# A change to a kernel

A Trainium2 kernel in Tile. Each change is traced through the code before it is run; then its result is given, and at the end why.

## The inputs

From the reference program:

~~~python
D_MODEL = 1024
BATCH = 1
SEQ = 1024
DEPTH = 1
DEC_BATCH = 8
DEC_SEQ = 8
PAST_LEN = 8192
PAGE_SIZE = 128
D_MIX = D_MODEL
A_WIDTH = D_MIX // 2
A_HEAD = 64
A_HEADS = A_WIDTH // A_HEAD
A_DECAY_LORA = 64
A_AAA_LORA = 64
A_GATE_LORA = 128
A_SHIFT_W = 3 * A_WIDTH + A_DECAY_LORA + A_AAA_LORA + A_GATE_LORA
B_WIDTH = D_MIX - A_WIDTH
B_HEAD = 128
B_HEADS = B_WIDTH // B_HEAD
B_CONV = 4
B_QKV = 3 * B_WIDTH
B_CHUNK = 64
B_PROJ_W = B_QKV + B_WIDTH + 2 * B_HEADS
IN_W = A_SHIFT_W + B_PROJ_W
D_FF = 2816
FFN_CONV = 3
PLE_DIM = 256
DN_ALPHA = (2.0 * DEPTH) ** 0.25
DN_BETA = (8.0 * DEPTH) ** -0.25
LN_EPS = 1e-5
GN_EPS = 64e-5
RMS_EPS = 1e-6
L2_EPS = 1e-12
kernel_name = 'hybrid_rwkv7_gdn_convffn_step'
F32 = jnp.float32
_first_inputs = setup_inputs
~~~

The reference program's inputs, by name, type and shape:

~~~text
x_prompt: float32 [1, 1024, 1024]
x_sample: float32 [8, 8, 1024]
p_prompt: float32 [1, 1, 1024, 256]
p_sample: float32 [1, 8, 8, 256]
state_a_wkv: float32 [1, 8, 8, 64, 64]
state_a_shift: float32 [1, 8, 1792]
state_b_ssm: float32 [1, 8, 4, 128, 128]
state_b_conv: float32 [1, 8, 3, 1536]
state_ffn_conv: float32 [1, 8, 2, 2816]
w_in: float32 [1, 1024, 3848]
a_mu: float32 [1, 1792]
a_w0: float32 [1, 512]
a_w_w2: float32 [1, 64, 512]
a_a0: float32 [1, 512]
a_w_a2: float32 [1, 64, 512]
a_w_g2: float32 [1, 128, 512]
a_k_k: float32 [1, 512]
a_k_a: float32 [1, 512]
a_r_k: float32 [1, 512]
a_gn_g: float32 [1, 512]
a_gn_b: float32 [1, 512]
b_conv_w: float32 [1, 4, 1536]
b_a_log: float32 [1, 4]
b_dt_bias: float32 [1, 4]
b_norm_g: float32 [1, 128]
w_o: float32 [1, 1024, 1024]
ln1_g: float32 [1, 1024]
ln1_b: float32 [1, 1024]
w_up: float32 [1, 1024, 5632]
f_conv_w: float32 [1, 3, 2816]
f_conv_b: float32 [1, 2816]
w_down: float32 [1, 2816, 1024]
ln2_g: float32 [1, 1024]
ln2_b: float32 [1, 1024]
w_ple: float32 [1, 256, 1024]
ple_g: float32 [1, 1024]
w_ple_gate: float32 [1, 1024, 1024]
~~~

## The kernel

This version passes the check below. Parts that the changes do not touch are left out, as marked.

~~~python
import math
from contextlib import ExitStack, contextmanager
import numpy as np
import concourse.bass as bass
import concourse.tile as tile
from concourse import mybir
F32 = mybir.dt.float32
F32R = mybir.dt.float32r
AF = mybir.ActivationFunctionType
ALU = mybir.AluOpType
PSUM = bass.MemoryType.PSUM
DRAM = bass.MemoryType.DRAM
D = 1024
KT = 8
NFF = 22
T = 1024
TB = 512
MB = 256
NCH = 4
NT = 8
ALPHA = 2.0 ** 0.25
KAPPA = math.exp(-0.5)
# ... lines 23 to 29 stand in the diff
    c = np.zeros((128, NCST), np.float32)
    p = np.arange(128)
    s = p % 64
    t = np.arange(64)
    c[:, C_ID:C_ID + 128] = np.eye(128)
    c[:, C_BO:C_BO + 128] = (p[:, None] // 64) == (p[None] // 64)
    c[:, C_ON:C_ON + 128] = 1.0
    same = (s[:, None] // 8) == (t[None] // 8)
    strict, incl = s[:, None] < t[None], s[:, None] <= t[None]
    c[:, C_MA:C_MA + 64] = strict
# ... lines 40 to 46 stand in the diff
    c[:, C_FO:C_FO + 64] = s[:, None] == t[None]
    c[:, C_BM:C_BM + 8] = (s[:, None] // 8) == np.arange(8)[None]
    c[:, C_EP:C_EP + 7] = [1e-12, 64e-5, 1e-6, 1e-5, -0.5 * math.log(128.0), 1.0, 4e-12]
    return c
def layout(x):
    f = {k: np.ascontiguousarray(np.asarray(v)) for k, v in x.items()}
    o = {}
    o["xp"] = f["x_prompt"].reshape(T, D)
    o["xs"] = f["x_sample"].reshape(64, D)
    xa = np.concatenate([o["xp"], o["xs"]], 0)
# ... lines 57 to 75 left out
    par = np.zeros((128, NPAR), np.float32)
    def put(c, v):
        v = v.reshape(-1, 128).T
        par[:, c:c + v.shape[1]] = v
# ... lines 80 to 103 left out
OUTS = {
# ... lines 105 to 108 left out
def unlayout(r):
    fo = [4, 5, 6, 7, 0, 1, 2, 3, 8, 9, 10, 11, 12, 13]
    out = [r["yp"].reshape(1, T, D), r["ys"].reshape(8, 8, D)]
    for b, a, h, s, c, f in ((1, "pa", "ph", "pb", "pc", "pf"), (8, "na", "nh", "nb", "nc", "nf")):
# ... lines 113 to 116 left out
        out.append(r[f].reshape(128, NFF, b, 2).transpose(2, 3, 1, 0).reshape(1, b, 2, 2816))
    return tuple(np.ascontiguousarray(v) for v in out)
class Kern:
    def __init__(s, ctx, tc, I, O):
        s.tc, s.nc, s.I, s.O = tc, tc.nc, I, O
        s.cp = ctx.enter_context(tc.tile_pool(name="const", bufs=1))
        s.mp = ctx.enter_context(tc.tile_pool(name="main", bufs=1))
        s.sp = s.mp
        s.ps = ctx.enter_context(tc.tile_pool(name="ps", bufs=4, space=PSUM))
        s.dp = ctx.enter_context(tc.tile_pool(name="dram", bufs=1, space=DRAM))
# ... lines 127 to 132 stand in the diff
        return f"{t}_{s.n}"
    def tl(s, shape, tag, bufs=1, dt=F32, pool=None):
        return (pool or s.sp).tile(list(shape), dt, tag=tag, name=s.nm(tag), bufs=bufs)
    def tmp(s, *shape):
        n = int(np.prod(shape[1:]))
        assert n <= 520, shape
        t = s.tl([128, 520], "tmp", bufs=s.ntmp)
        v = t[:shape[0], :n]
        if len(shape) == 2:
            return v
        names = "abcde"[:len(shape) - 1]
        return v.rearrange(f"p ({' '.join(names)}) -> p {' '.join(names)}", **dict(zip(names, shape[1:])))
    def otmp(s, nt):
        return s.tl([128, 512], "otmp", 3)[:, :2 * nt].rearrange("p (a t) -> p a t", a=2)
    def bank(s, tag="aux"):
        return s.tl([128, 512], tag, bufs=s.nbank[tag], pool=s.ps)
# ... lines 149 to 157 stand in the diff
    def act(s, out, in_, f=AF.Copy, **kw):
        s.nc.scalar.activation(out, in_, f, **kw)
    def tt(s, out, a, b, op, eng=None):
        (eng or s.nc.vector).tensor_tensor(out, a, b, op)
    def mul(s, out, a, b, eng=None):
        s.tt(out, a, b, ALU.mult, eng)
    def add(s, out, a, b, eng=None):
        s.tt(out, a, b, ALU.add, eng)
    def stt(s, out, a, sc, b, op0=ALU.mult, op1=ALU.add):
        s.nc.vector.scalar_tensor_tensor(out, a, sc, b, op0, op1)
    def ts(s, out, a, s1, s2=None, op0=ALU.mult, op1=None, eng=None):
        if s2 is None:
            (eng or s.nc.vector).tensor_scalar(out, a, s1, None, op0)
# ... lines 171 to 180 stand in the diff
            s.act(out, in_, AF.Ln, **kw)
    def rsqrt(s, out, in_, scale, eps, post=None):
        p = out.shape[0]
        s.ln(out, in_, scale=scale, bias=s.cst[:p, eps:eps + 1])
        if post is None:
            s.act(out, out, AF.Exp, scale=-0.5)
        else:
            s.act(out, out, AF.Exp, scale=-0.5, bias=s.cst[:p, post:post + 1])
# ... lines 189 to 198 left out
    def setup(s):
        nc, I = s.nc, s.I
        s.cst = s.tl([128, NCST], "cst", pool=s.cp)
        s.par = s.tl([128, NPAR], "par", pool=s.cp)
        s.w2 = s.tl([128, 512], "w2", pool=s.cp)
# ... lines 204 to 211 left out
        s.ident = s.cst[:, C_ID:C_ID + 128]
# ... lines 213 to 228 left out
        s.zeros = s.tl([128, 128], "zeros", dt=F32R, pool=s.cp)
        s.act(s.zeros, s.cst[:, C_BM:C_BM + 1].broadcast_to([128, 128]), AF.Copy, scale=0.0)
        s.tails = [s.tl([128, 26, 3], "tail%d" % i, pool=s.cp) for i in range(3)]
        nc.gpsimd.memset(s.tails[-1], 0.0)
        s.od = [s.tl([128, KT, n], "od%d" % i, pool=s.dp) for i, n in enumerate((TB, TB, 64))]
        s.uad = s.tl([128, 14, 8, 8], "uad", pool=s.dp)
        s.ubd = s.tl([128, 12, 8, 8], "ubd", pool=s.dp)
        s.zd = s.tl([128, 4, 64], "zd", pool=s.dp)
        s.SA, s.SB = [], []
        s.uq = nc.scalar
# ... lines 239 to 247 stand in the diff
            nc.gpsimd.memset(s.SA[g], 0.0)
            nc.gpsimd.memset(s.SB[g], 0.0)
    def hcol(s, c):
        c = P_KA + 4 - P_W0 if c == P_NG else c - P_W0
        return s.hpar[:, c:c + 1]
# ... lines 253 to 259 stand in the diff
        return x[k // 2][:, 0, k % 2, :], x[k // 2][:, 1, k % 2, :]
    def hilo(s):
        v = s.tl([128, D], "X", 3, dt=F32R, pool=s.c0)
        return v[:, :TB], v[:, TB:]
    def ubuf(s):
        return s.tl([128, TB], "u", 2) if s.late else s.st()
    def hraw(s):
        return s.tl([128, TB], "hraw", 3) if s.late else s.wraw()
    def st(s, n=TB):
        return s.tl([128, TB + 4], "st", 4, pool=s.mp)[:, :n]
    def load_x(s, src, more=None):
# ... lines 271 to 293 left out
    def wchunk(s, src, to=None):
# ... lines 295 to 321 left out
    def proj_pair(s, x, xs, wsrc):
        acc = [s.bank("acc") for _ in range(2)]
        sacc = s.sbank() if xs is not None else None
        for k0 in range(0, KT, 2):
            hi, lo = s.wchunk(wsrc[:, k0:k0 + 2, :].rearrange("p k c -> p (k c)"))
            for k in range(k0, k0 + 2):
                st, sp = k == 0, k == KT - 1
                c0 = (k - k0) * 256
# ... lines 330 to 349 left out
        nc, I = s.nc, s.I
# ... lines 351 to 356 left out
        s.bad[tb] = s.store_gates(acc[2], [(0, TB), (32, TB)])
# ... lines 358 to 410 left out
    def gate_rows(s, bad, n, seg, cmask, mlen):
        nc = s.nc
        b, a, u, v, nb, nbe = (s.tmp(4, n) for _ in range(6))
        nc.sync.dma_start(b, bad[0])
        nc.sync.dma_start(a, bad[1])
        s.act(u, b, AF.Exp, scale=-1.0)
        s.ts(u, u, 1.0, op0=ALU.add)
        beta = b
        nc.vector.reciprocal(beta, u)
        s.ts(a, a, s.par[0:4, P_DT:P_DT + 1], op0=ALU.add)
        s.act(u, a, AF.Abs)
        s.act(u, u, AF.Exp, scale=-1.0)
        s.ln(u, u, bias=s.cst[0:4, EP_1:EP_1 + 1])
        s.stt(v, a, 0.0, u, ALU.max, ALU.add)
        s.ts(a, v, s.eal[0:4])
        G = v
        for c in range(0, n, mlen):
            nc.vector.tensor_tensor_scan(G[:, c:c + mlen], s.cst[0:4, cmask:cmask + mlen], a[:, c:c + mlen],
                                         0.0, ALU.mult, ALU.add)
        eG = a
        s.act(eG, G, AF.Exp)
        Gs = G.rearrange("p (c t) -> p c t", t=seg)
        us = u.rearrange("p (c t) -> p c t", t=seg)
        s.tt(us, Gs[:, :, seg - 1:seg].broadcast_to(list(Gs.shape)), Gs, ALU.subtract)
        s.act(u, u, AF.Exp)
        s.ts(nb, beta, -1.0)
        s.mul(nbe, nb, eG)
        s.ts(beta, beta, 0.5)
        np_ = max(n // 128, 1)
        m = min(n, 128)
        q = s.bank()
        for i in range(np_):
            for j, r in enumerate((G, beta, nbe, u)):
                s.tr(q[:m, i * 16 + j * 4:i * 16 + j * 4 + 4], r[:, i * m:(i + 1) * m])
        tm = s.tl([128, 4, 4, 4], "tm", 2)
        s.act(tm[:m, :np_].rearrange("p a b c -> p (a b c)"), q[:m, :16 * np_])
        d = s.tl([3, 4, n], s.nm("gd"), pool=s.dp)
        for j, r in enumerate((nb, eG, G)):
            nc.sync.dma_start(d[j], r)
        return tm, d
    def a_shift(s, U, f0, nt, out=None):
# ... lines 452 to 475 stand in the diff
        s.ts(Lw, Lw, 1.0, op0=ALU.add)
        return Lw, Aa
    def a_prep(s, XW, gates, Uk, Ur, Uv, norms, g, nt, seg, cmask, nch):
        nc = s.nc
        ns = nt // seg
        w = 2 * nt
        Xk = s.a_shift(Uk, 2 * g, nt)
        k2 = s.tmp(128, 2, nt)
        for j in range(2):
            s.act(k2[:, j, :], Xk[:, j, :], AF.Square, scale=s.col(P_KK + 2 * g + j))
# ... lines 486 to 489 left out
        Xv = s.a_shift(Uv, 8 + 2 * g, nt)
# ... lines 491 to 499 left out
        s.act(PI, k2, AF.Exp, scale=0.5 * KAPPA)
        PC = s.tl([128, 2, 8], "PC", 2)[:, :, :ns]
        nc.vector.tensor_copy(PC, P[:, :, :, seg])
        AR = s.tl([128, 2 * nch * 128], "AR", 2).rearrange("p (a c s t) -> p a c s t", a=2, c=nch, s=2)
        BK = s.tl([128, 2 * nch * 128], "BK").rearrange("p (a c s t) -> p a c s t", a=2, c=nch, s=2)
# ... lines 505 to 519 left out
        def half(x, e):
            return x[64 * e:64 * e + 64].rearrange("p a (c t) -> p (a c) t", t=64)
        def slot(e, i):
            return BK[64 * e:64 * e + 64, :, :, i, :].rearrange("p a c t -> p (a c) t")
        for e in range(2):
            s.mul(slot(e, e), half(Xk, e), half(PI, e))
        s.stt(PI, Aa, 1.0, PI, ALU.add, ALU.mult)
        for e in range(2):
            s.stt(slot(e, 1 - e), half(nk, e), -0.5, half(PI, e), ALU.mult, ALU.mult)
        for j in range(2):
            s.stt(Xr[:, j, :], Xr[:, j, :], s.col(P_RK + 2 * g + j), Xk[:, j, :], ALU.mult, ALU.mult)
        BO = s.tl([128, 512], "BO", 2)[:, :w].rearrange("p (a t) -> p a t", a=2)
# ... lines 532 to 538 stand in the diff
        st["room"] = MG.rearrange("p e c a t -> p e (c a t)")[:, :, 256:]
        MG = MG[:, :, :nch]
        BT = s.tl([128, NCH, 2, 128], "BT", 2)[:, :nch]
        UV = s.tl([128, 2, NCH, 2, 64], "UV", 2)[:, :, :nch]
        cc = min(nch, 2)
        n = 2 * cc
# ... lines 545 to 555 stand in the diff
        for c0 in range(0, nch, 2):
            b = s.bank()
            for i in range(n):
# ... lines 559 to 571 stand in the diff
        while gens:
            gens = [g for g in gens if next(g, True) is None]
    def a_solve(s, st, c, R):
        UV = st["UV"]
        b = s.sbank()
# ... lines 577 to 583 stand in the diff
    def a_step(s, st, c, O):
        MG, UV, AR, BT, PC, g = (st[k] for k in ("MG", "UV", "AR", "BT", "PC", "g"))
        S = s.SA[g]
        b = s.sbank()
        s.zero(b[:, :128])
        for k in range(2):
            for p in range(2):
                for e in range(2):
                    r, q = 64 * e, 64 * (1 - e)
                    o = b[q:q + 64, p * 64:(p + 1) * 64]
                    if k == 0:
                        s.mm(o, AR[r:r + 64, p, c, 0, :], S[r:r + 64, p, :], False, False)
                    else:
                        s.mm(o, MG[r:r + 64, e, c, p, 0:64], UV[r:r + 64, e, c, p, :], False, p == 1)
        R = s.tl([128, 2, 64], "RA", 2)
        s.act(R.rearrange("p a v -> p (a v)"), b[:, :128])
        yield
# ... lines 601 to 627 stand in the diff
        s.stt(X, t, 1.0, X, ALU.add, ALU.mult)
    def b_conv(s, U, f0, nt, X):
        q = U.shape[2]
        L = U.shape[3] - 3
        for j in range(2):
            xv = X[:, j, :].rearrange("p (q t) -> p q t", q=q)
            c = P_CW + (f0 + j) * 4
            s.act(xv, U[:, j, :, 0:L], AF.Identity, scale=s.col(c))
# ... lines 636 to 639 left out
    def norms(s, todo):
        for w, x, out, eps, post in todo:
            b = s.bank()[:, :2 * x.shape[2]]
            s.mm(b, w, x)
            s.ln(flat(out), b, w is todo[0][0], bias=s.cst[:, eps:eps + 1])
        for w, x, out, eps, post in todo:
            s.act(out, out, AF.Exp, scale=-0.5, bias=0.0 if post is None else s.cst[:, post:post + 1])
    def b_keys(s, Uk, Uq, g, nt):
        out, norms = [], []
        for U, f0, tag, post in ((Uk, 0, "KN", None), (Uq, 4, "QE", EP_Q)):
            X = s.b_conv(U, f0 + 2 * g, nt, s.tl([128, 512], tag, 2)[:, :2 * nt].rearrange("p (a t) -> p a t", a=2))
            Q = s.tmp(128, 2, nt)
            s.act(Q, X, AF.Square)
# ... lines 653 to 762 stand in the diff
        w = 2 * nt
        C, Q, R = (s.otmp(nt) for _ in range(3))
        b = s.bank()[:, :w]
        s.mm(b, s.bones, OA)
        s.stt(flat(C), b, -1.0 / 64, flat(OA))
        s.act(flat(Q), flat(C), AF.Square)
        s.act(R, OB, AF.Square)
        b = s.bank()[:, :w]
        s.mm(b, s.bones, Q)
        s.ln(flat(Q), b, scale=1.0 / 64, bias=s.cst[:, EP_GN:EP_GN + 1])
        b = s.bank()[:, :w]
        s.mm(b, s.ones, R)
        s.ln(flat(R), b, False, scale=1.0 / 128, bias=s.cst[:, EP_RMS:EP_RMS + 1])
        s.act(Q, Q, AF.Exp, scale=-0.5)
        s.act(R, R, AF.Exp, scale=-0.5)
# ... lines 778 to 783 left out
        for j in range(2):
            p = 2 * g + j
            s.mm(b[:, j * nt:(j + 1) * nt], s.g2[:, p * 128:(p + 1) * 128], SG)
        s.mul(flat(C), flat(C), b[:, :w])
        s.nc.sync.dma_start(da, C)
        Z = s.otmp(nt)
        s.nc.sync.dma_start(Z, zsrc)
        s.silu2(Z, Q)
        s.stt(flat(R), flat(OB), s.hcol(P_NG), flat(R), ALU.mult, ALU.mult)
# ... lines 793 to 808 stand in the diff
        N, Y, tmp = s.iN, s.iY, s.it
        DD = s.DD[0]
        s.DD = s.DD[::-1]
        for h, y, t in s.systems(sa, sb):
            s.uq.dma_start(dT[:, h * nh + y:h * nh + y + t.shape[1], :], t)
        n = 4 * ns
        for k in range(4):
            s.uq.dma_start(N[k * ns:(k + 1) * ns], dT[16 * k:16 * k + 16, :ns, 16 * k:16 * k + 16].rearrange("r y t -> y r t"))
        nc.vector.tensor_copy(Y[:n], N[:n])
        for j in range(1, 15):
            m = 15 - j
            y = Y[:n, 0:j]
            t = tmp[:n, :j * m].rearrange("p (c i) -> p c i", c=j)
            s.mul(t, N[:n, j:j + 1, j + 1:].broadcast_to([n, j, m]), y[:, :, j:j + 1].broadcast_to([n, j, m]))
            s.add(y[:, :, j + 1:], y[:, :, j + 1:], t)
# ... lines 824 to 833 stand in the diff
            for h in range(2):
                for q in range(2):
                    s.uq.dma_start(DT[64 * h + 32 * q:64 * h + 32 * q + 16],
# ... lines 837 to 892 stand in the diff
        XW = s.XW[half]
        UA = [s.halo_load(raw, n, tb, half, g, 1, f0) for n, f0 in (("k", 0), ("r", 4), ("v", 8))]
        UB = [s.halo_load(raw, n, tb, half, g, 3, f0) for n, f0 in (("k2", 14), ("q2", 18))]
        keys, norms = s.b_keys(*UB, g, MB)
        sa = s.a_prep(XW, lambda: s.a_gates(XW, g, MB), *UA, norms, g, MB, 64, C_SM, NCH)
        for X, Q in keys:
# ... lines 899 to 905 stand in the diff
        return sa, sb, Z
    def scan(s, tb, half, g, st):
        sa, sb, Z = st
# ... lines 909 to 916 stand in the diff
        d = s.od[tb]
        ts = slice(half * MB, (half + 1) * MB)
        s.out(sa, sb, o, Z[0][Z[1]][:, :, Z[2]], d[:, 2 * g:2 * g + 2, ts], d[:, 4 + 2 * g:6 + 2 * g, ts])
    def sample_load(s, d, st, halo):
        nc = s.nc
        a = s.tmp(128, 2, 8, 8 + halo)
        t = s.tmp(128, 2, 8 * (8 + halo))
# ... lines 924 to 932 left out
    def sample_prep(s, g):
        nc, I, O = s.nc, s.I, s.O
        if g == 0:
            s.rows[2] = s.gate_rows(s.bad[2], 64, 8, C_SS, 64)
            U = s.sample_load(s.uad[:, 12:14], I["ssh"][:, 12:14].unsqueeze(3), 1)
            s.sample_last(O["nh"][:, 12:14], U, 1)
            s.XW[2] = s.a_lora(U, 64)
        UA = []
# ... lines 941 to 944 left out
        UB = []
        for f0 in (0, 4):
            f = slice(f0 + 2 * g, f0 + 2 * g + 2)
            UB.append(s.sample_load(s.ubd[:, f], I["sc"][:, f], 3))
            s.sample_last(O["nc"][:, f], UB[-1], 3)
        keys, norms = s.b_keys(*UB, g, 64)
        sa = s.a_prep(s.XW[2], lambda: s.a_gates(s.XW[2], g, 64), *UA, norms, g, 64, 8, C_SS, 1)
        for X, Q in keys:
            s.mul(X, X, Q)
        s.a_gram(sa, C_MS)
# ... lines 955 to 961 stand in the diff
        return sa, sb, Z
    def spread(s, room, srcs):
        for i in range(2):
            v = room[:, i, 32 * i:32 * i + 544].rearrange("p (e x) -> p e x", e=4)
            for j, src in enumerate(srcs):
                s.nc.vector.tensor_copy(v[:, :, 64 * j:64 * j + 8],
                                        src[:, 32 * i:32 * i + 32].rearrange("p (e t) -> p e t", e=4))
        return lambda e: room[:, e // 4, e % 4 * 128:e % 4 * 128 + 128]
    def sample_scan(s, g, st):
        nc, I, O = s.nc, s.I, s.O
        sa, sb, Z = st
        bm = s.cst[:, C_BM:C_BM + 8]
        AR, MG, UV, BT, PC = (sa[k] for k in ("AR", "MG", "UV", "BT", "PC"))
# ... lines 975 to 1005 left out
        OA = s.tl([128, 2, MB], "OA").rearrange("p a t -> p (a t)")[:, :128].rearrange("p (a t) -> p a t", a=2)
        s.add(OA, b[:, :128].rearrange("p (a t) -> p a t", a=2), RO[:, :, 1].rearrange("p a b t -> p a (b t)"))
        for p in range(2):
            b = s.sbank()
            for e in range(2):
                X = s.tmp(128, 8, 64)
# ... lines 1012 to 1017 left out
        KN, QE, M, KD, GL = (sb[k] for k in ("KN", "QE", "MB", "KD", "GL"))
# ... lines 1019 to 1022 left out
        room = sa["room"]
# ... lines 1024 to 1031 left out
        U = s.b_solve(sb, 0, s.b_rhs(sb, 0, b))
# ... lines 1033 to 1037 left out
        OB = s.tl([128, 2, MB], "OB").rearrange("p a t -> p (a t)")[:, :128].rearrange("p (a t) -> p a t", a=2)
        s.act(OB, b[:, :128].rearrange("p (a t) -> p a t", a=2))
        for h in range(2):
            for i in range(2):
                Si = S0[h][i]
                s.mul(Si, Si, GL[:, h, 4 * i:4 * i + 4].unsqueeze(2).broadcast_to([128, 4, 128]))
                X = s.tmp(128, 4, 128)
# ... lines 1045 to 1051 left out
    def sample_out(s, g, st, o):
        sa, sb, Z = st
        s.out(sa, sb, o, Z, s.od[2][:, 2 * g:2 * g + 2], s.od[2][:, 4 + 2 * g:6 + 2 * g])
    def states_out(s):
# ... lines 1056 to 1059 left out
        last = s.tmp(128, 14)
# ... lines 1061 to 1118 left out
    def affine(s, xs, i, halves=(0, 1)):
        for h in halves:
            g, b = s.lnrow(i, h), s.lnrow(i + 1, h)
            for x in xs:
                m = x.shape[0]
                xv = x[:, h * 512:(h + 1) * 512]
                s.mul(xv, xv, g[:m])
                s.add(xv, xv, b[:m])
    def transposed(s, xs, i, c0, x, tag, dst=None):
# ... lines 1128 to 1164 left out
    def ple(s):
        nc, I = s.nc, s.I
        for tb in range(3):
# ... lines 1168 to 1179 left out
            for h in range(2):
                hs = slice(h * 512, h * 512 + 512)
# ... lines 1182 to 1199 left out
    def dense_first(s, n, act, w, res, dst, norm=None):
        nc = s.nc
        gb = []
        for h in range(2):
            hs = slice(h * 512, h * 512 + 512)
# ... lines 1205 to 1216 left out
    def norm_first(s, src, dst, i, x):
        nc = s.nc
        for p in range(2):
            X = [s.tl([128, D], "X", 3, pool=s.c0) for _ in range(2)]
            rows = [slice((2 * p + t) * 128, (2 * p + t + 1) * 128) for t in range(2)]
# ... lines 1222 to 1237 left out
        s.act(t, h, AF.Tanh, scale=0.5)
# ... lines 1239 to 1241 left out
    def ffn_first(s, x):
        ft = s.tl([128, NFF, 2], "ftail1", pool=s.cp)
        for f in range(NFF):
            acc, _ = s.proj_pair(x, None, s.I["w_up"][f])
# ... lines 1246 to 1258 left out
    def wo_second(s):
        nc, I = s.nc, s.I
        X = [s.tl([128, D], "X2", 5) for _ in range(4)]
        XS = s.tl([128, D], "X2", 5)[:64]
# ... lines 1263 to 1270 left out
        W = []
        for h in range(2):
            hs = slice(h * 512, h * 512 + 512)
# ... lines 1274 to 1286 left out
        nc, I = s.nc, s.I
# ... lines 1288 to 1344 left out
    def gate(s, tb, halves, alt, x, X, xs=None, XS=None):
        nc, I, O = s.nc, s.I, s.O
        W = []
        for h in halves:
            hs = slice(h * 512, h * 512 + 512)
# ... lines 1350 to 1367 left out
    def run(s):
        nc, I = s.nc, s.I
# ... lines 1370 to 1382 left out
        with s.tc.tile_pool(name="c0", bufs=1) as c0:
            s.c0 = c0
            with s.tc.tile_pool(name="mix", bufs=1) as p:
# ... lines 1386 to 1425 left out
            with s.tc.tile_pool(name="rest", bufs=1) as p:
# ... lines 1427 to 1435 left out
                with s.fill():
                    X1, XS = s.wo_second()
# ... lines 1438 to 1465 left out
def kernel(**inputs):
# ... lines 1467 to 1470 left out
    I = {k: nc.dram_tensor(k, v.shape, mybir.dt.from_np(v.dtype), kind="ExternalInput").ap()
         for k, v in arrays.items()}
    O = {k: nc.dram_tensor("out_" + k, v, F32, kind="ExternalOutput").ap() for k, v in OUTS.items()}
# ... lines 1474 to 1477 left out
~~~

## The check

Each version is built for the chip and then run in the instruction-level simulator with its race detector on. The run must end, and the outputs must be finite and agree with the reference within bounds. A version can fail by a data race, a semaphore race, a deadlock, NaN or inf, wrong values, a read of memory that it has not written, or a refusal by the build. The simulator fills memory that was never written with NaN and refuses most reads of bytes that still belong to an earlier tile. Tile gives a tile its slot at its first write; tiles of one tag take their slots in the order in which the code first writes them, while other ready work may be reordered; a deadlock over slots is found when the kernel is built.

## Change 1, to the kernel above

~~~diff
--- before.py
+++ after.py
@@ -23,7 +23,8 @@
 P_MU, P_W0, P_A0, P_KK, P_KA, P_RK, P_GNG, P_GNB = 0, 14, 18, 22, 26, 30, 34, 38
 P_CW, P_NG, P_FW, P_FB, P_AL, P_DT, P_LN, NPAR = 42, 90, 91, 157, 179, 180, 181, 213
 C_ID, C_BO, C_ON, C_MA, C_MS, C_NG, C_NS, C_SM, C_SS, C_FO, C_BM, C_EP, NCST = (
-    0, 128, 256, 384, 512, 640, 704, 768, 1024, 1088, 1152, 1160, 1167)
+    0, 128, 256, 384, 512, 640, 768, 832, 1088, 1152, 1216, 1224, 1231)
+LB = 128
 EP_L2, EP_GN, EP_RMS, EP_LN, EP_Q, EP_1, EP_L2X4 = range(C_EP, C_EP + 7)
 GROUPS = [(n, g) for g in range(2) for n in ("k", "r", "v", "k2", "q2", "v2", "z")]
 def constants():
@@ -40,7 +41,7 @@
     c[:, C_MA + 64:C_MA + 128] = incl
     c[:, C_MS:C_MS + 64] = strict & same
     c[:, C_MS + 64:C_MS + 128] = incl & same
-    c[:, C_NG:C_NG + 64] = np.where(incl, 0.0, -1e30)
+    c[:, C_NG:C_NG + LB] = np.where(p[:, None] <= np.arange(LB)[None], 0.0, -1e30)
     c[:, C_NS:C_NS + 64] = np.where(incl & same, 0.0, -1e30)
     c[:, C_SM:C_SM + 256] = np.arange(256)[None] % 64 != 0
     c[:, C_SS:C_SS + 64] = t[None] % 8 != 0
@@ -127,6 +128,8 @@
         s.bad, s.raw, s.rows, s.XW = {}, {}, {}, {}
         s.nbank = {"acc": 4, "aux": 2, "scan": 2}
         s.n = 0
+        s.row = None
+        s.nosync = mybir.DependencyInfo(mybir.DependencyClass.NoSync, mybir.DependencyReason.DATA)
         s.fillp = 1000000
     def nm(s, t):
         s.n += 1
@@ -149,9 +152,20 @@
     def sbank(s):
         return s.bank("scan")
     def mm(s, out, lhsT, rhs, start=True, stop=True):
-        s.nc.tensor.matmul(out, lhsT=lhsT, rhs=rhs, start=start, stop=stop)
+        i = s.nc.tensor.matmul(out, lhsT=lhsT, rhs=rhs, start=start, stop=stop)
+        if s.row is not None:
+            if s.row:
+                s.tc.add_manual_dep(i.ins, s.row[-1], s.nosync, reason="order")
+            s.row.append(i.ins.name)
+    @contextmanager
+    def inrow(s):
+        s.row = []
+        yield
+        s.row = None
     def zero(s, out):
-        s.mm(out, s.zeros[:, :out.shape[0]], s.zeros[:, :out.shape[1]], True, False)
+        n = out.shape[1] // 128
+        z = s.zeros.unsqueeze(1).broadcast_to([128, n, 128])
+        s.mm(out.rearrange("p (n t) -> p n t", n=n), s.zeros[:, :out.shape[0]], z, True, False)
     def tr(s, out, in_):
         k = in_.shape[0]
         s.nc.tensor.transpose(out, in_, s.ident[:k, :k])
@@ -171,10 +185,9 @@
         else:
             (eng or s.nc.vector).tensor_scalar(out, a, s1, s2, op0, op1)
     def lnset(s):
-        dep = mybir.DependencyInfo(mybir.DependencyClass.NoSync, mybir.DependencyReason.DATA)
         last = s.nc.cur_bb.bb.instructions[-1]
         i = s.nc.scalar.preload_act_table_set("natural_log_exp_and_others")
-        s.tc.add_manual_dep(i.ins, last.name, dep, reason="table set")
+        s.tc.add_manual_dep(i.ins, last.name, s.nosync, reason="table set")
         return s.tc.issue_after(i.ins)
     def ln(s, out, in_, first=True, **kw):
         with s.lnset() if first else ExitStack():
@@ -239,9 +252,10 @@
         s.iN = s.tl([96, 16, 16], "iN")
         s.iY = s.tl([96, 16, 16], "iY")
         s.it = s.tl([96, 56], "it")
-        s.DD = [s.tl([128, 12, 64], "DD%d" % i) for i in range(2)]
+        s.DD = [(s.tl([128, 8, 64], "DA%d" % i), s.tl([128, 4, LB], "DB%d" % i)) for i in range(2)]
         for t in s.DD:
-            nc.gpsimd.memset(t, 0.0)
+            for u in t:
+                nc.gpsimd.memset(u, 0.0)
         for g in range(2):
             s.SA.append(s.tl([128, 2, 64], "SA%d" % g, 2))
             s.SB.append(s.tl([128, 2, 128], "SB%d" % g, 2))
@@ -253,7 +267,7 @@
     def col(s, c, n=1):
         return s.par[:, c:c + n]
     def wraw(s):
-        return s.tl([128, 512], "wraw", 6, pool=s.mp)
+        return s.tl([128, 512], "wraw", 4, pool=s.mp)
     def xtiles(s):
         return [s.tl([128, 2, 2, TB], "x", 4, dt=F32R, pool=s.mp) for _ in range(KT // 2)]
     def xk(s, x, k):
@@ -452,24 +466,25 @@
         X = s.tmp(128, 2, nt) if out is None else out
         q = U.shape[2]
         for j in range(2):
-            xv = X[:, j, :].rearrange("p (q t) -> p q t", q=q)
+            xv = (X[j] if out else X[:, j, :]).rearrange("p (q t) -> p q t", q=q)
             s.act(xv, U[:, j, :, :-1], AF.Identity, scale=s.col(P_MU + f0 + j))
             s.stt(xv, U[:, j, :, 1:], s.omu[:, f0 + j:f0 + j + 1], xv)
         return X
     def a_lora(s, U, nt):
-        XW = s.tl([128, 2, MB], "xw", 2).rearrange("p a t -> p (a t)")[:, :2 * nt].rearrange("p (a t) -> p a t", a=2)
+        XW = s.tl([128, MB], "xw", 2)[:, :nt], s.tl([128, MB], "SG", 2)[:, :nt]
         s.a_shift(U, 12, nt, XW)
-        s.act(XW[0:64, 0, :], XW[0:64, 0, :], AF.Tanh)
-        s.act(XW[:, 1, :], XW[:, 1, :], AF.Tanh, scale=0.5)
-        s.ts(XW[:, 1, :], XW[:, 1, :], 0.5, 0.5, ALU.mult, ALU.add)
+        s.act(XW[0][0:64], XW[0][0:64], AF.Tanh)
+        s.act(XW[1], XW[1], AF.Tanh, scale=0.5)
+        s.ts(XW[1], XW[1], 0.5, 0.5, ALU.mult, ALU.add)
         return XW
     def a_gates(s, XW, g, nt):
         Lw, Aa = s.tmp(128, 2, nt), s.tmp(128, 2, nt)
         bs = [s.bank() for _ in range(2)]
-        for j in range(2):
-            p = 2 * g + j
-            for b, r0 in zip(bs, (0, 64)):
-                s.mm(b[:, j * nt:(j + 1) * nt], s.w2[r0:r0 + 64, p * 128:(p + 1) * 128], XW[r0:r0 + 64, 0, :])
+        with s.inrow():
+            for j in range(2):
+                p = 2 * g + j
+                for b, r0 in zip(bs, (0, 64)):
+                    s.mm(b[:, j * nt:(j + 1) * nt], s.w2[r0:r0 + 64, p * 128:(p + 1) * 128], XW[0][r0:r0 + 64])
         for b, dst, pc in zip(bs, (Lw, Aa), (P_W0, P_A0)):
             for j in range(2):
                 s.act(dst[:, j, :], b[:, j * nt:(j + 1) * nt], AF.Tanh, scale=0.5, bias=s.hcol(pc + 2 * g + j))
@@ -532,7 +547,7 @@
         b = s.bank()
         s.mm(b[:, :w], s.bones, Xr)
         s.mul(flat(BO), b[:, :w], flat(Xv))
-        return dict(SG=XW[:, 1, :], PC=PC, AR=AR, BK=BK, Xv=Xv, BO=BO, nch=nch, nt=nt, seg=seg, g=g)
+        return dict(SG=XW[1], PC=PC, AR=AR, BK=BK, Xv=Xv, BO=BO, nch=nch, nt=nt, seg=seg, g=g)
     def a_gram(s, st, cm):
         nch, AR, BK, Xv = st["nch"], st["AR"], st["BK"], st["Xv"]
         MG = s.tl([128, 2, NCH, 2, 128], "MG", 2)
@@ -545,11 +560,12 @@
         mask = s.cst[:, cm:cm + 128].unsqueeze(1).broadcast_to([128, n, 128])
         for c0 in range(0, nch, 2):
             bs = [s.bank() for _ in range(2)]
-            for i in range(n):
-                c, p = c0 + i // 2, i % 2
-                for e, b in enumerate(bs):
-                    r = 64 * e
-                    s.mm(b[:, i * 128:(i + 1) * 128], BK[r:r + 64, p, c, :, :], AR[r:r + 64, p, c, :, :])
+            with s.inrow():
+                for i in range(n):
+                    c, p = c0 + i // 2, i % 2
+                    for e, b in enumerate(bs):
+                        r = 64 * e
+                        s.mm(b[:, i * 128:(i + 1) * 128], BK[r:r + 64, p, c, :, :], AR[r:r + 64, p, c, :, :])
             for e, b in enumerate(bs):
                 s.mul(MG[:, e, c0:c0 + cc].rearrange("p c h t -> p (c h) t"),
                       b[:, :n * 128].rearrange("p (h t) -> p h t", h=n), mask)
@@ -559,13 +575,15 @@
                 c, p = c0 + i // 2, i % 2
                 s.tr(b[:, i * 128:(i + 1) * 128], BK[:, p, c, :, :].rearrange("p s t -> p (s t)"))
             s.act(BT[:, c0:c0 + cc].rearrange("p c a t -> p (c a t)"), b[:, :n * 128])
-            b = s.bank()
-            for i in range(n):
-                c, p = c0 + i // 2, i % 2
-                s.tr(b[:64, i * 128:(i + 1) * 128], Xv[:, p, c * 64:(c + 1) * 64])
-            b = b[:64, :n * 128].rearrange("p (a e v) -> p a e v", a=n, e=2)
-            for e in range(2):
-                s.act(UV[64 * e:64 * e + 64, e, c0:c0 + cc].rearrange("p c a v -> p (c a) v"), b[:, :, e, :])
+        b = s.bank()
+        nq = nch // cc
+        for i in range(2 * nq):
+            q, p = i // 2, i % 2
+            s.tr(b[:64 * cc, i * 128:(i + 1) * 128], Xv[:, p, q * 64 * cc:(q + 1) * 64 * cc])
+        b = b[:, :nq * 256].rearrange("p (q a e v) -> p q a e v", q=nq, a=2, e=2)
+        for e in range(2):
+            for i in range(cc):
+                s.act(UV[64 * e:64 * e + 64, e, i::cc], b[64 * i:64 * i + 64, :, :, e, :])
         st.update(MG=MG, BT=BT, UV=UV)
     def together(s, *gens):
         gens = list(gens)
@@ -577,7 +595,7 @@
         for p in range(2):
             for e in range(2):
                 r = 64 * (1 - e)
-                s.mm(b[r:r + 64, p * 64:(p + 1) * 64], st["DD"][r:r + 64, 2 * c + p, :], R[r:r + 64, p, :])
+                s.mm(b[r:r + 64, p * 64:(p + 1) * 64], st["DD"][0][r:r + 64, 2 * c + p, :], R[r:r + 64, p, :])
         for e in range(2):
             r = 64 * (1 - e)
             s.act(UV[r:r + 64, e, c].rearrange("p a v -> p (a v)"), b[r:r + 64, :128])
@@ -601,27 +619,23 @@
         s.a_solve(st, c, R)
         yield
         b = s.sbank()
-        for p in range(2):
-            for e in range(2):
-                r = 64 * e
-                s.mm(b[r:r + 64, p * 64:(p + 1) * 64], BT[:, c, p, r:r + 64], UV[:, e, c, p, :])
+        s.zero(b[:, :256])
+        for k in range(3):
+            for p in range(2):
+                for e in range(2):
+                    r = 64 * e
+                    o = b[r:r + 64, 128 + p * 64:192 + p * 64]
+                    if k == 0:
+                        s.mm(b[r:r + 64, p * 64:(p + 1) * 64], BT[:, c, p, r:r + 64], UV[:, e, c, p, :], False, False)
+                    elif k == 1:
+                        s.mm(o, UV[:, e, c, p, :], MG[:, e, c, p, 64:128], False, False)
+                    else:
+                        s.mm(o, S[r:r + 64, p, :], AR[r:r + 64, p, c, 1, :], False, p == 1)
         N = s.tl([128, 2, 64], "SA%d" % g, 2)
         s.add(N, S, b[:, :128].rearrange("p (a v) -> p a v", a=2))
         s.mul(N, N, PC[:, :, c:c + 1].broadcast_to([128, 2, 64]))
         s.SA[g] = N
-        yield
-        b = s.sbank()
-        s.zero(b[:, :128])
-        for k in range(2):
-            for p in range(2):
-                for e in range(2):
-                    r = 64 * e
-                    o = b[r:r + 64, p * 64:(p + 1) * 64]
-                    if k == 0:
-                        s.mm(o, S[r:r + 64, p, :], AR[r:r + 64, p, c, 1, :], False, False)
-                    else:
-                        s.mm(o, UV[:, e, c, p, :], MG[:, e, c, p, 64:128], False, p == 1)
-        s.act(O[:, :, c * 64:(c + 1) * 64], b[:, :128].rearrange("p (a t) -> p a t", a=2))
+        s.act(O[:, :, c * 64:(c + 1) * 64], b[:, 128:256].rearrange("p (a t) -> p a t", a=2))
     def silu2(s, X, t=None):
         t = s.tmp(*X.shape) if t is None else t
         s.act(t, X, AF.Tanh, scale=0.5)
@@ -653,110 +667,100 @@
             out.append((X, Q))
             norms.append((s.ones, Q, Q, EP_L2X4, post))
         return out, norms
-    def b_prep(s, keys, Uv, rows, g, t0, nt, seg, nch):
+    def b_prep(s, keys, Uv, rows, g, t0, nt, seg, L):
         nc = s.nc
+        nq = nt // L
         tm, gd = rows
         Xv = s.b_conv(Uv, 8 + 2 * g, nt, s.tmp(128, 2, nt))
         (KN, _), (QE, _) = keys
-        KQ = s.tl([128, 2 * nch * 128], "BK").rearrange("p (a c s t) -> p a c s t", a=2, c=nch, s=2)
+        KQ = s.tl([128, 4 * nt], "BK").rearrange("p (a c s t) -> p a c s t", a=2, c=nq, s=2)
         EG = s.tmp(128, 2, nt)
         NB = s.tmp(128, 2, nt)
         nc.sync.dma_start(NB, gd[0:1, 2 * g:2 * g + 2, t0:t0 + nt].broadcast_to([128, 2, nt]))
         nc.sync.dma_start(EG, gd[1:2, 2 * g:2 * g + 2, t0:t0 + nt].broadcast_to([128, 2, nt]))
-        s.mul(KQ[:, :, :, 0, :], KN.rearrange("p a (c t) -> p a c t", t=64), NB.rearrange("p a (c t) -> p a c t", t=64))
-        s.act(KQ[:, :, :, 1, :], QE.rearrange("p a (c t) -> p a c t", t=64))
+        s.mul(KQ[:, :, :, 0, :], KN.rearrange("p a (c t) -> p a c t", t=L), NB.rearrange("p a (c t) -> p a c t", t=L))
+        s.act(KQ[:, :, :, 1, :], QE.rearrange("p a (c t) -> p a c t", t=L))
         s.mul(QE, QE, EG)
         GL = s.tl([128, 2, 8], "GL", 2)[:, :, :nt // seg]
         nc.vector.tensor_copy(GL, EG[:, :, seg - 1::seg])
-        return dict(KN=KN, QE=QE, KQ=KQ, Xv=Xv, GL=GL, tm=tm, gd=gd, t0=t0, nt=nt, seg=seg, nch=nch, g=g)
+        return dict(KN=KN, QE=QE, KQ=KQ, Xv=Xv, GL=GL, tm=tm, gd=gd, t0=t0, nt=nt, seg=seg, L=L, nq=nq, g=g)
     def b_gram(s, st, cn):
         nc = s.nc
-        KN, KQ, Xv, tm, gd, t0, nch, nt, g = (st[k] for k in ("KN", "KQ", "Xv", "tm", "gd", "t0", "nch", "nt", "g"))
-        npr = max(nch // 2, 1)
-        par = min(nch, 2)
-        m = 64 * par
+        KN, KQ, Xv, tm, gd, t0, m, nq, g = (st[k] for k in ("KN", "KQ", "Xv", "tm", "gd", "t0", "L", "nq", "g"))
         q0 = t0 // 128
-        n = 2 * npr
+        n = 2 * nq
         hs = slice(2 * g, 2 * g + 2)
-        M = s.tl([128, 2, 2, 2, 64], "MB", 2)[:, :npr]
-        KD = s.tl([128, 2, 256], "KD", 2)[:, :npr]
-        VB = s.tl([128, 2, 256], "VB", 2)[:, :npr]
-        E = s.tmp(128, 2, 2, 64)[:, :npr]
-        for i in range(par):
-            for q in range(npr):
-                c = 2 * q + i
-                nc.sync.dma_start(E[64 * i:64 * i + 64, q],
-                                  gd[2:3, hs, t0 + c * 64:t0 + c * 64 + 64].broadcast_to([64, 2, 64]))
-        for q in range(npr):
+        M = s.tl([128, 2, 2, 2, LB], "MB", 2)[:, :nq, :, :, :m]
+        KD = s.tl([128, 2, 256], "KD", 2)[:, :nq]
+        VB = s.tl([128, 2, 256], "VB", 2)[:, :nq]
+        E = s.tmp(128, nq, 2, m)
+        for q in range(nq):
+            nc.sync.dma_start(E[:m, q], gd[2:3, hs, t0 + q * m:t0 + (q + 1) * m].broadcast_to([m, 2, m]))
+        for q in range(nq):
             for h in range(2):
-                s.stt(E[:m, q, h, :], E[:m, q, h, :], tm[:m, q0 + q, 0, 2 * g + h:2 * g + h + 1], s.cst[:m, cn:cn + 64],
+                s.stt(E[:m, q, h, :], E[:m, q, h, :], tm[:m, q0 + q, 0, 2 * g + h:2 * g + h + 1], s.cst[:m, cn:cn + m],
                       ALU.subtract, ALU.add)
         Ef = E[:m].rearrange("p q h t -> p (q h) t")
         s.act(Ef, Ef, AF.Exp)
-        b = s.bank()
-        for q in range(npr):
-            for i in range(par):
-                c = 2 * q + i
+        for q in range(nq):
+            b = s.bank()
+            for h in range(2):
+                s.mm(b[:m, h * 2 * m:(h + 1) * 2 * m], KN[:, h, q * m:(q + 1) * m], KQ[:, h, q, :, :])
+            s.mul(M[:m, q], b[:m, :4 * m].rearrange("p (h s t) -> p h s t", h=2, s=2),
+                  E[:m, q].unsqueeze(2).broadcast_to([m, 2, 2, m]))
+        for src, dst, kind in ((KN, KD, 3), (Xv, VB, 1)):
+            b = s.bank()
+            for q in range(nq):
                 for h in range(2):
                     j = 2 * q + h
-                    s.mm(b[64 * i:64 * i + 64, j * 128:(j + 1) * 128], KN[:, h, c * 64:(c + 1) * 64], KQ[:, h, c, :, :])
-        s.mul(M[:m].rearrange("p q h s t -> p (q h) s t"), b[:m, :n * 128].rearrange("p (h s t) -> p h s t", h=n, s=2),
-              Ef.unsqueeze(2).broadcast_to([m, n, 2, 64]))
-        for src, dst, kind in ((KN, KD, 3), (Xv, VB, 1)):
-            b = s.bank()
-            for q in range(npr):
-                for h in range(2):
-                    j = 2 * q + h
-                    s.tr(b[:m, j * 128:(j + 1) * 128], src[:, h, q * 128:q * 128 + m])
-            s.mul(dst[:m].rearrange("p q (h d) -> p q h d", h=2), b[:m, :n * 128].rearrange("p (q h d) -> p q h d", q=npr, h=2),
-                  tm[:m, q0:q0 + npr, kind, hs].unsqueeze(3).broadcast_to([m, npr, 2, 128]))
+                    s.tr(b[:m, j * 128:(j + 1) * 128], src[:, h, q * m:(q + 1) * m])
+            s.mul(dst[:m].rearrange("p q (h d) -> p q h d", h=2), b[:m, :n * 128].rearrange("p (q h d) -> p q h d", q=nq, h=2),
+                  tm[:m, q0:q0 + nq, kind, hs].unsqueeze(3).broadcast_to([m, nq, 2, 128]))
         st.update(MB=M, KD=KD, VB=VB)
-    def b_rhs(s, st, c, b):
-        q, r, g = c // 2, 64 * (c % 2), st["g"]
+    def b_rhs(s, st, q, b):
+        m, g = st["L"], st["g"]
         tm, q0 = st["tm"], st["t0"] // 128
-        R = s.tl([128, 256], "RB", 2)
-        for h in range(2):
-            s.stt(R[r:r + 64, h * 128:(h + 1) * 128], b[r:r + 64, h * 128:(h + 1) * 128],
-                  tm[r:r + 64, q0 + q, 2, 2 * g + h:2 * g + h + 1], st["VB"][r:r + 64, q, h * 128:(h + 1) * 128])
+        R = s.tl([128, 256], "RB")
+        for h in range(2):
+            hc = slice(h * 128, (h + 1) * 128)
+            s.stt(R[:m, hc], b[:m, hc], tm[:m, q0 + q, 2, 2 * g + h:2 * g + h + 1], st["VB"][:m, q, hc])
         return R
-    def b_solve(s, st, c, R):
-        q, r = c // 2, 64 * (c % 2)
-        b = s.sbank()
-        for h in range(2):
-            s.mm(b[r:r + 64, h * 128:(h + 1) * 128], st["DD"][r:r + 64, st["b0"] + 2 * q + h, :],
-                 R[r:r + 64, h * 128:(h + 1) * 128])
-        U = s.tl([128, 256], "UB", 2)
-        s.act(U[r:r + 64], b[r:r + 64, :256])
+    def b_solve(s, st, q, R):
+        m = st["L"]
+        b = s.sbank()
+        for h in range(2):
+            s.mm(b[:m, h * 128:(h + 1) * 128], st["DD"][1][:m, 2 * q + h, :m], R[:m, h * 128:(h + 1) * 128])
+        U = s.tl([128, 256], "UB")
+        s.act(U[:m], b[:m, :256])
         return U
-    def b_step(s, st, c, O):
-        KN, QE, M, KD, GL, g = (st[k] for k in ("KN", "QE", "MB", "KD", "GL", "g"))
-        q, r = c // 2, 64 * (c % 2)
+    def b_step(s, st, q, O):
+        KN, QE, M, KD, GL, L, g = (st[k] for k in ("KN", "QE", "MB", "KD", "GL", "L", "g"))
         S = s.SB[g]
-        b = s.sbank()
-        for h in range(2):
-            s.mm(b[r:r + 64, h * 128:(h + 1) * 128], KN[:, h, c * 64:(c + 1) * 64], S[:, h, :])
-        R = s.b_rhs(st, c, b)
+        ts = slice(q * L, (q + 1) * L)
+        b = s.sbank()
+        for h in range(2):
+            s.mm(b[:, h * 128:(h + 1) * 128], KN[:, h, ts], S[:, h, :])
+        R = s.b_rhs(st, q, b)
         yield
-        U = s.b_solve(st, c, R)
         yield
-        b = s.sbank()
-        for h in range(2):
-            s.mm(b[:, h * 128:(h + 1) * 128], KD[r:r + 64, q, h * 128:(h + 1) * 128], U[r:r + 64, h * 128:(h + 1) * 128])
+        U = s.b_solve(st, q, R)
+        yield
+        yield
+        b = s.sbank()
+        for h in range(2):
+            s.mm(b[:, h * 128:(h + 1) * 128], KD[:, q, h * 128:(h + 1) * 128], U[:, h * 128:(h + 1) * 128])
         N = s.tl([128, 2, 128], "SB%d" % g, 2)
         for h in range(2):
-            s.stt(N[:, h, :], S[:, h, :], GL[:, h, c:c + 1], b[:, h * 128:(h + 1) * 128])
+            s.stt(N[:, h, :], S[:, h, :], GL[:, h, q:q + 1], b[:, h * 128:(h + 1) * 128])
         s.SB[g] = N
         yield
         b = s.sbank()
-        s.zero(b[:, :128])
-        for k in range(2):
-            for h in range(2):
-                o = b[:, h * 64:(h + 1) * 64]
-                if k == 0:
-                    s.mm(o, S[:, h, :], QE[:, h, c * 64:(c + 1) * 64], False, False)
-                else:
-                    s.mm(o, U[r:r + 64, h * 128:(h + 1) * 128], M[r:r + 64, q, h, 1, :], False, h == 1)
-        s.act(O[:, :, c * 64:(c + 1) * 64], b[:, :128].rearrange("p (a t) -> p a t", a=2))
+        for h in range(2):
+            o = b[:, h * 128:(h + 1) * 128]
+            s.mm(o, S[:, h, :], QE[:, h, ts], True, False)
+            s.mm(o, U[:, h * 128:(h + 1) * 128], M[:, q, h, 1, :], False, True)
+        s.act(O[:, :, ts], b[:, :256].rearrange("p (a t) -> p a t", a=2))
+        yield
     def out(s, sa, sb, o, zsrc, da, db):
         OA, OB = o
         nt, BO, SG, g = sa["nt"], sa["BO"], sa["SG"], sa["g"]
@@ -793,16 +797,25 @@
         s.mul(R, R, Z)
         s.nc.sync.dma_start(db, R)
     def systems(s, sa, sb):
-        par = min(sa["nch"], 2)
         for h in range(2):
             r = 64 * h
             yield h, 0, sa["MG"][r:r + 64, 1 - h].rearrange("p c h t -> p (c h) t")[:, :, 0:64]
-            if h < par:
-                yield h, 2 * sa["nch"], sb["MB"][r:r + 64, :, :, 0, :].rearrange("p q h t -> p (q h) t")
+            if r < sb["L"]:
+                yield h, 2 * sa["nch"], sb["MB"][r:r + 64, :, :, 0, r:r + 64].rearrange("p q h t -> p (q h) t")
+    def block(s, sa, h, y):
+        na = 2 * sa["nch"]
+        r = 64 * h
+        A, B = sa["DD"]
+        if y < na:
+            return A[r:r + 64, y]
+        return B[r:r + 64, y - na, r:r + 64]
+    def blocks(s, D, sa, rows, h, o, m):
+        return D[0][rows, :2 * sa["nch"], o:o + m], D[1][rows, :, 64 * h + o:64 * h + o + m]
     def invert(s, sa, sb, small):
         nc = s.nc
         nch = sa["nch"]
-        nh = 2 * nch + 2 * max(nch // 2, 1)
+        nb = 2 * sb["nq"]
+        nh = 2 * nch + nb
         ns = nh + (2 * nch if small else nh)
         dT = s.tl([64, 24, 64], "inv_t", 2, pool=s.dp)
         d1, d2 = (s.tl([96, 16, 16], t, 2, pool=s.dp) for t in ("inv_x", "inv_y"))
@@ -824,10 +837,12 @@
         nc.vector.memset(Y[:n].rearrange("p a b -> p (a b)")[:, 0::17], 1.0)
         s.uq.dma_start(d1[:n], Y[:n])
         if small:
-            nc.vector.memset(DD[:, :nh], 0.0)
+            for t in DD:
+                nc.vector.memset(t, 0.0)
         else:
-            for o in (16, 48):
-                nc.vector.memset(DD[:, :, o:o + 16], 0.0)
+            for t in DD:
+                t = t.rearrange("p y t -> p (y t)").rearrange("p (b c) -> p b c", c=32)
+                nc.vector.memset(t[:, :, 16:32], 0.0)
             DT = s.tl([128, 12, 16], "DT")
             nc.vector.tensor_copy(N[:n], Y[:n].rearrange("p c i -> p i c"))
             s.uq.dma_start(d2[:n], N[:n])
@@ -837,56 +852,83 @@
                                    d2[2 * q * ns + h * nh:2 * q * ns + h * nh + nh].rearrange("y r t -> r y t"))
             sa["DT"] = DT
         for h in range(2):
-            m = 2 * nch if small and h else nh
             for k in range(4):
-                s.uq.dma_start(DD[64 * h + 16 * k:64 * h + 16 * k + 16, :m, 16 * k:16 * k + 16],
-                               d1[k * ns + h * nh:k * ns + h * nh + m].rearrange("y r t -> r y t"))
+                rows = slice(64 * h + 16 * k, 64 * h + 16 * k + 16)
+                y = k * ns + h * nh
+                for t, n in zip(s.blocks(DD, sa, rows, h, 16 * k, 16), (2 * nch, 0 if small and h else nb)):
+                    if n:
+                        s.uq.dma_start(t[:, :n], d1[y:y + n].rearrange("y r t -> r y t"))
+                    y += n
         sa["DD"] = sb["DD"] = DD
-        sb["b0"] = 2 * nch
     def merge(s, sa, sb):
         DD, DT = sa["DD"], sa["DT"]
-        T = [(h, y + i, t[:, i]) for h, y, t in s.systems(sa, sb) for i in range(t.shape[1])]
-        W = s.otmp(256).rearrange("p a t -> p (a t)")[:, :192].rearrange("p (y t) -> p y t", t=16)
-        b = s.sbank()
-        for h, y, t in T:
+        T = [(h, y + i, t[:, i], s.block(sa, h, y + i)) for h, y, t in s.systems(sa, sb) for i in range(t.shape[1])]
+        def room(n):
+            return s.otmp(256).rearrange("p a t -> p (a t)")[:, :12 * n].rearrange("p (y t) -> p y t", t=n)
+        def put(rows, h, o, b, n):
+            b = b.rearrange("p (y t) -> p y t", t=n)
+            A, B = s.blocks(DD, sa, rows, h, o, n)
+            s.act(A, b[:, :8])
+            s.act(B, b[:, 8:])
+        W = room(16)
+        b = s.sbank()
+        for h, y, t, D in T:
             for q in range(2):
                 r, o = 64 * h + 32 * q, 32 * q
                 s.mm(b[r:r + 32, y * 16:y * 16 + 16], t[o:o + 16, o:o + 32], DT[r:r + 16, y, :])
         s.act(W.rearrange("p y t -> p (y t)"), b[:, :192])
         b = s.sbank()
-        for h, y, t in T:
+        for h, y, t, D in T:
             for q in range(2):
                 r, o = 64 * h + 32 * q, 32 * q
-                s.mm(b[r:r + 16, y * 16:y * 16 + 16], W[r:r + 32, y, :], DD[r:r + 32, y, o + 16:o + 32])
+                s.mm(b[r:r + 16, y * 16:y * 16 + 16], W[r:r + 32, y, :], D[o:o + 32, o + 16:o + 32])
         for h in range(2):
             for q in range(2):
                 r, o = 64 * h + 32 * q, 32 * q
-                s.act(DD[r:r + 16, :, o + 16:o + 32], b[r:r + 16, :192].rearrange("p (y t) -> p y t", t=16))
-        X1, V2 = (s.otmp(256).rearrange("p a t -> p (a t)")[:, :384].rearrange("p (y t) -> p y t", t=32) for _ in range(2))
-        b = s.sbank()
-        for h, y, t in T:
+                put(slice(r, r + 16), h, o + 16, b[r:r + 16, :192], 16)
+        X1, V2 = room(32), room(32)
+        b = s.sbank()
+        for h, y, t, D in T:
             r = 64 * h
-            s.mm(b[r:r + 32, y * 32:y * 32 + 32], DD[r:r + 32, y, 0:32], s.ident[r:r + 32, r:r + 32])
+            s.mm(b[r:r + 32, y * 32:y * 32 + 32], D[0:32, 0:32], s.ident[r:r + 32, r:r + 32])
         for h in range(2):
             s.act(X1[64 * h:64 * h + 32].rearrange("p y t -> p (y t)"), b[64 * h:64 * h + 32, :384])
         b = s.sbank()
-        for h, y, t in T:
+        for h, y, t, D in T:
             r = 64 * h
             s.mm(b[r + 32:r + 64, y * 32:y * 32 + 32], t[0:32, 32:64], X1[r:r + 32, y, :])
         for h in range(2):
             r = 64 * h + 32
             s.act(V2[r:r + 32].rearrange("p y t -> p (y t)"), b[r:r + 32, :384])
         b = s.sbank()
-        for h, y, t in T:
+        for h, y, t, D in T:
             r = 64 * h
-            s.mm(b[r:r + 32, y * 32:y * 32 + 32], V2[r + 32:r + 64, y, :], DD[r + 32:r + 64, y, 32:64])
+            s.mm(b[r:r + 32, y * 32:y * 32 + 32], V2[r + 32:r + 64, y, :], D[32:64, 32:64])
         for h in range(2):
             r = 64 * h
-            s.act(DD[r:r + 32, :, 32:64], b[r:r + 32, :384].rearrange("p (y t) -> p y t", t=32))
+            put(slice(r, r + 32), h, 32, b[r:r + 32, :384], 32)
+    def merge_b(s, sb):
+        D = sb["DD"][1]
+        X, V = (s.otmp(256).rearrange("p a t -> p (a t)")[:, :256] for _ in range(2))
+        b = s.sbank()
+        for i in range(4):
+            s.mm(b[0:64, i * 64:i * 64 + 64], D[0:64, i, 0:64], s.ident[0:64, 0:64])
+        s.act(X[0:64], b[0:64, :256])
+        yield
+        b = s.sbank()
+        for i in range(4):
+            s.mm(b[64:128, i * 64:i * 64 + 64], sb["MB"][0:64, i // 2, i % 2, 0, 64:128], X[0:64, i * 64:i * 64 + 64])
+        s.act(V[64:128], b[64:128, :256])
+        yield
+        b = s.sbank()
+        for i in range(4):
+            s.mm(b[0:64, i * 64:i * 64 + 64], V[64:128, i * 64:i * 64 + 64], D[64:128, i, 64:128])
+        s.act(D[0:64, :, 64:128], b[0:64, :256].rearrange("p (y t) -> p y t", t=64))
+        yield
     def prep(s, tb, half, g):
         raw = s.raw[tb]
         if half == 0 and g == 0:
-            s.rows[tb] = s.gate_rows(s.bad[tb], TB, 64, C_SM, 256)
+            s.rows[tb] = s.gate_rows(s.bad[tb], TB, LB, C_ON, LB)
         if g == 0:
             s.XW[half] = s.a_lora(s.halo_load(raw, "g", tb, half, 0, 1, 12), MB)
         ts = slice(half * MB, (half + 1) * MB)
@@ -899,7 +941,7 @@
             s.mul(X, X, Q)
         s.a_gram(sa, C_MA)
         Uv = s.halo_load(raw, "v2", tb, half, g, 3, 22)
-        sb = s.b_prep(keys, Uv, s.rows[tb], g, half * MB, MB, 64, NCH)
+        sb = s.b_prep(keys, Uv, s.rows[tb], g, half * MB, MB, LB, LB)
         Z = (raw, ("z", g), ts)
         s.b_gram(sb, C_NG)
         s.invert(sa, sb, False)
@@ -909,8 +951,15 @@
         s.merge(sa, sb)
         OA = s.tl([128, 2, MB], "OA")
         OB = s.tl([128, 2, MB], "OB")
-        for c in range(NCH):
-            s.together(s.a_step(sa, c, OA), s.b_step(sb, c, OB))
+        def a_all():
+            for c in range(NCH):
+                yield from s.a_step(sa, c, OA)
+                yield
+        def b_all():
+            yield from s.merge_b(sb)
+            for q in range(MB // LB):
+                yield from s.b_step(sb, q, OB)
+        s.together(a_all(), b_all())
         return OA, OB
     def mix_out(s, tb, half, g, st, o):
         sa, sb, Z = st
@@ -955,7 +1004,7 @@
         f = slice(8 + 2 * g, 10 + 2 * g)
         Uv = s.sample_load(s.ubd[:, f], I["sc"][:, f], 3)
         s.sample_last(O["nc"][:, f], Uv, 3)
-        sb = s.b_prep(keys, Uv, s.rows[2], g, 0, 64, 8, 1)
+        sb = s.b_prep(keys, Uv, s.rows[2], g, 0, 64, 8, 64)
         Z = s.zd[:, 2 * g:2 * g + 2]
         s.b_gram(sb, C_NS)
         s.invert(sa, sb, True)
~~~

### Trace

1. Hunks in order.
- Constants: `C_NG` becomes 128 wide, later columns move, `LB = 128`.
- `__init__`, `mm`, `inrow`, `zero`: NoSync edges between matmuls; `zero` takes multiples of 128 columns.
- `lnset`: shares `s.nosync`.
- `DD` splits into `DA` [128,8,64] and `DB` [128,4,128].
- `wraw`: 6 slots become 4.
- `a_shift`, `a_lora`, `a_gates`: `XW` becomes a pair, tags `xw` and `SG`.
- `a_gram`: rowed matmuls, `UV` filled from 128-token transposes.
- `a_solve`, `a_step`: two banks merged into one.
- `b_*`: chunk 128; `MB` doubles, `RB` and `UB` go to one slot.
- `systems`, `invert`, `merge`, new `merge_b`.
- `prep`, `scan`, `sample_prep`: arguments and generators.

2. Constants. 640+128=768, +64=832, +256=1088, +64=1152, +64=1216, +8=1224, +7=1231. Every start matches its width. `C_NG` compares `p` itself with 0..127, which a 128-row chunk needs. `C_NS` stays 64 wide and is read as `cn:cn + m` with m=64.

3. Gates. `gate_rows(..., TB, LB, C_ON, LB)` scans 128 columns at a time, each from 0.0, with multiplier 1.0, so G restarts at 0, 128, 256, 384. `Gs[:, :, seg - 1:seg]` is the end of each 128 segment, and `GL` takes columns 127 and 255, two values for `q` 0 and 1. `tm` was already stored by 128 rows, and `q0` is 0 or 2.

4. Does `inrow` give a cycle? `add_manual_dep(i.ins, s.row[-1], ...)` points from the new matmul to the previous one, as `lnset` points to `last.name`. Edges follow code order, and the pair of aux banks is first written in that order. No cycle.

5. `zero`: 128 columns give n=1, 256 give n=2; the moving operand repeats `s.zeros`, which `setup` wrote. Callers in left-out lines cannot be seen; the old form bounded them to 128 columns.

6. `a_lora`: `X[j] if out` gets a tuple, so `X[0]`, `X[1]` are [128,nt]. `a_gates` reads `XW[0][r0:r0 + 64]`, and `SG=XW[1]`. Both halves are written by `act` and `stt` before the reads.

7. `UV` fill. nch=4, cc=2, nq=2. Transpose i=0: q=0,p=0, tokens 0..127; i=3: q=1,p=1, tokens 128..255; 512 columns fill one bank. Copy e, i: partitions 64i.. hold chunks 2q+i, and `i::cc` picks chunks i and i+2. Shapes are [64,2,2,64] on both sides. Sample: cc=1, nq=1, output rows 0..63, read `b[0:64]`. The unwritten upper rows are not read.

8. `a_step`. `zero(b[:, :256])` sets every bit in the bank. k=0 adds state terms into columns 0..127, k=1 and k=2 add outputs into 128..255, all with start False, so no bits are cleared halfway. `N` reads `S` before `SA[g]` is replaced, and the output matmul reads the old local `S`. DVE reads 0..127 and ACT reads 128..255 of the same bank: could they collide? Tile orders two engines on one bank within a tile, so they are serialised. In k=2, row tile 0 writes rows 0..63 and row tile 64 writes rows 64..127, thus different quadrants; the measured error in the skill needs the same quadrant.

9. `b_gram`. E is 2·2·128=512, within 520. Per q, two matmuls of 256 columns fill 512 exactly. M rows 0..127 and all columns are written before `systems` reads `[r:r + 64, ..., 0, r:r + 64]`. q stride 512 and h stride 256 merge. `KQ` is 4·256=1024 elements, the same as `BK`.

10. `invert`. nh=8+4=12, ns=24, matching `inv_t`. `d1` row y=k·24+12h: 8 rows to DA, then 4 to DB at columns 64h+16k. Small: nh=4, ns=6; h=0 writes 2+2, h=1 writes 2 and skips DB. Before reuse, columns 16..31 of every 32 are cleared, which covers rows above the second diagonal block of each pair. DB's lower-left quarter is zero from `memset` and no later line writes it with anything but zero.

11. `merge`. `D[o:o + 32, o + 16:o + 32]` is relative to rows r, so q=1, h=1 reads rows 96..127, columns 112..127 of DB. `put` writes y 0..7 to DA and 8..11 to DB, from 12·16=192 or 12·32=384 columns. Stale columns 32..47 of rows 0..31 are not read until `put(..., 32, ...)` overwrites them.

12. `merge_b`. X = D11ᵀ; V = N12ᵀX = (D11 N12)ᵀ on partitions 64..127; then VᵀD22 = D11 N12 D22 goes to rows 0..63, columns 64..127. i//2, i%2 matches block 2q+h. X and V are read only where written; two `otmp` of three slots.

13. `b_step` output. Per h: start True, then False. Could the second head's start clear the first head's bits between its two matmuls? That gives wrong values if the order were h0, h1, h0. Tile keeps two TensorE instructions on one bank in queue order, and TensorE matmuls run in program order, so the first head has finished adding.

14. Slots. `scan` banks are all drained before each `yield`. `RB` at q=1 waits for `b_solve` at q=0; `UB` at q=1 waits for the output matmul at q=0, which is earlier in code. `SB` and `SA` keep two slots. `b_all` runs `merge_b` through before `b_solve`; generators yield None until exhausted. `wraw` at 4: its users are partly in left-out lines, so a deadlock there cannot be shown; the late `hraw` counterpart works with 3.

15. Space per partition: DD +2048, MB +4096, RB and UB −2048, wraw −4096, constants +256; `xw` plus `SG` equal the old `xw`. The net is +256 bytes, and no total can be formed.

16. Left-out sample lines read `M` and `KD` under kept names with L=64 shapes. `sb["nch"]` and `b0` are gone; no printed line reads them.

17. The riskiest new access is the pair of start True groups in one bank in `b_step`, closed by same-bank queue order in Tile. Unseen remainders are `wraw` slots and 256 bytes of space. The forecast is a pass.

Verdict before the run: it passes the check (chance of passing: 77 in 100).

### Result

The version passed the check. It also gave the right result on a Trainium2 chip.

## Why change 1 passed

A near version deadlocked:

~~~text
DeadlockException: Deadlock detected!
Tile xw_334_1567 (needed by I-1569, InstActivation from kernel.py::173) is waiting for a slot of tag 'xw' of pool 'mix' (bufs=1); all of that tag's slots are held by xw_231_1053.
Tile st_1374_7139 (needed by I-7140, InstDMACopy from kernel.py::1259) is waiting for a slot of tag 'st' of pool 'main' (bufs=4); all of that tag's slots are held by st_1326_6935, st_1327_6939, st_1328_6943, st_1329_6947.
If the tiles on a line above must be live at the same time, raise bufs= for their tag or give some of them another tag.
  line 1523, in kernel: with tile.TileContext(nc) as tc:
~~~

From that version to this one:

~~~diff
--- before.py
+++ after.py
@@ -472,5 +472,5 @@
         return X
     def a_lora(s, U, nt):
-        XW = s.tl([128, MB], "xw")[:, :nt], s.tl([128, MB], "SG", 2)[:, :nt]
+        XW = s.tl([128, MB], "xw", 2)[:, :nt], s.tl([128, MB], "SG", 2)[:, :nt]
         s.a_shift(U, 12, nt, XW)
         s.act(XW[0][0:64], XW[0][0:64], AF.Tanh)
@@ -731,5 +731,5 @@
         for h in range(2):
             s.mm(b[:m, h * 128:(h + 1) * 128], st["DD"][1][:m, 2 * q + h, :m], R[:m, h * 128:(h + 1) * 128])
-        U = s.tl([128, 256], "UB", 2)
+        U = s.tl([128, 256], "UB")
         s.act(U[:m], b[:m, :256])
         return U
~~~

The change splits `XW` into two tiles, and the place where that could most easily break is how many `xw` tiles must live at once. `prep` writes `s.XW[half]` only at `g == 0`, while `a_gates(XW, g, MB)` reads it again at `g == 1`. If the other half's `a_lora` comes between, both tiles are live. The order of the `prep` calls is left out, but the message of the near version, in which one `xw` tile waits for another, fits that order.

`s.tl([128, MB], "xw", 2)` gives each half a slot. The kernel before the change also had two, in its [128, 2, MB] tile.

The near version wrote `s.tl([128, MB], "xw")`, which is one slot. Its message names the pair: `xw_334_1567`, needed by an activation, waits for `xw_231_1053`. The rule comes from the message and from how Tile gives slots: when all of a tag's slots are held, a new tile of that tag waits until a holder is released, and that release needs all of its readers. The holder's remaining reader is likely the `g == 1` `a_gates`, held behind the waiting write. The `st` line is likely a consequence.

The other difference takes `UB` to one slot, 1024 bytes less, which offsets the 1024 bytes of the second `xw` slot. The message does not name `UB`.

The trace in hindsight. The forecast was right. One phrase of step 8 is false: `zero(b[:, :256])` does not set every bit in the bank. By the Trainium skill (PSUM), its start clears the bank's bits and its write sets only those of columns 0..255. The later matmuls of that bank use only these columns, so the conclusion of the step stands. Step 14 did the deciding kind of work, on slots, and closed `RB`, `UB`, `SA` and `SB`, but it left out `xw`. Step 6 checked only the shapes and that both tiles are written before they are read, and step 15 only that `xw` plus `SG` keep the old space; neither counted how long an `XW` tile lives across `g`. Steps 5, 14 and 16 rested on left-out lines (`zero` callers, `wraw` users, sample code). The build and the run settle those doubts, including the 256 bytes of step 15. On the chip, the right result was also obtained with the two groups of step 13.

To carry over. When a tile that is stored in a dictionary and read again in a later group is split or given a new tag, count how many of its tiles are live between the first write and that last read, and compare that with `bufs`.
